# A change to a kernel

A Trainium2 kernel in raw Bass. Each change is traced through the code before it is run; then its result is given, and at the end why.

## The inputs

From the reference program:

~~~python
D_MODEL = 1024
BATCH = 1
SEQ = 512
DEPTH = 1
N_META = 16
CONV_WIDTH = D_MODEL
CONV_KERNEL = 31
RWKV_HEAD = 64
RWKV_HEADS = D_MODEL // RWKV_HEAD
RWKV_WIDTH = RWKV_HEADS * RWKV_HEAD
DECAY_LORA = 64
ICLR_LORA = 64
GATE_LORA = 160
D_FF = 2816
FFN_KERNEL = 3
ALPHA = (2.0 * DEPTH) ** 0.25
BETA = (8.0 * DEPTH) ** -0.25
LN_EPS = 1e-5
GN_EPS = 64e-5
N_RWKV_COLS = 3 * RWKV_WIDTH + DECAY_LORA + ICLR_LORA + GATE_LORA
N_IN = 2 * CONV_WIDTH + N_RWKV_COLS + 2 * D_MODEL
_first_inputs = first_inputs
_narrow_inputs = first_inputs
DEPTH_2 = 2
GRID_W = 64
CTX_LEN = 256
BRANCH_W = 512
NA_HEADS = 8
NA_DH = BRANCH_W // NA_HEADS
NA_WIN_R = 8
NA_WIN_C = 16
DA_HEADS = 4
DA_DH = 64
DA_VD = 2 * DA_DH
DA_QK = DA_HEADS * 2 * DA_DH
GM_GROUPS = 4
GM_CHUNK = 128
GM_GW = BRANCH_W // GM_GROUPS
N_BRANCH = 3
N_EXPERTS = 16
EC_CAPACITY = 2
EXPERT_FF = 1024
Q_BLOCK = 128
ROPE_THETA = 10000.0
ROPE_AXIS = DA_DH // 2
N_MOD = 6
EPS = 1e-6
KV_COLS = sum(KV_SIZES)
def setup_inputs(seed=0):
    out = dict(first_inputs(seed))
    for name, value in second_inputs(seed + 1).items():
        if name != "x":
            out[name + "_2"] = value
    return out
def setup_inputs(seed=0):
    import zlib
    import numpy as np
    out = dict(_drawn_inputs(seed))
    spreads = {}
    factors = {'ctx_2': 4.238,
     'b_ada_2': 6.24,
     'g_norm1_2': 8.0,
     'g_norm2_2': 8.0,
     'na_rpb_2': 8.0,
     'da_lam_q1_2': 8.0,
     'da_lam_k1_2': 8.0,
     'da_lam_q2_2': 8.0,
     'da_lam_k2_2': 39.652,
     'da_subln_g_2': 8.0,
     'gm_ln_g_2': 8.0,
     'gm_ln_b_2': 8.0,
     'gm_b_s_2': 8.0}
    for name, (base, spread) in spreads.items():
        noise = np.random.default_rng([zlib.crc32(name.encode()), seed]).standard_normal(out[name].shape)
        drawn = base * np.exp(spread * noise) if base else spread * noise
        out[name] = jnp.asarray(drawn.astype(out[name].dtype))
    for name, factor in factors.items():
        out[name] = (out[name] * factor).astype(out[name].dtype)
    return out
~~~

## The kernel

This version passes the check below. Parts that the changes do not touch are left out, as marked.

~~~python
from contextlib import ExitStack
import numpy as np
import concourse.bass as bass
from concourse import mybir
F32 = mybir.dt.float32
U32 = mybir.dt.uint32
ALU = mybir.AluOpType
ACT = mybir.ActivationFunctionType
AX = mybir.AxisListType
ds = bass.ds
P = 128
D = 1024
KT = D // P
N_META = 16
SEQ = 512
# ... lines 16 to 19 left out
HD = 64
# ... lines 21 to 29 left out
LN_EPS, GN_EPS, RMS_EPS = 1e-5, 64e-5, 1e-6
EXP_HALF = float(np.exp(-0.5))
SLOT = 4096
# ... lines 33 to 60 left out
CTX = 256
T2 = CTX + SEQ
GRID_W, WIN_R, WIN_C = 64, 8, 16
ROWS2 = SEQ // GRID_W
P_COLS, NEAR = P // ROWS2, 32
N_BAND = (P_COLS + NEAR - 1) * ROWS2
BW = 512
NA_H, DA_H = 8, 4
N_EXP, EXP_FF = 16, 1024
# ... lines 70 to 74 left out
def constants_two():
# ... lines 76 to 83 left out
    for block, start in zip((0, 1, edge), starts):
        column = block * P_COLS + i[:, None] // ROWS2
# ... lines 86 to 118 left out
    tile, slot, used, last, step = 0, 0, [0, 0], [0, 0], 0
# ... lines 120 to 155 left out
def build(nc, I, out):
# ... lines 157 to 162 left out
    A = ctx.enter_context(nc.sbuf_tensor("arena", [P, 53200], F32))
    PS = ctx.enter_context(nc.psum_tensor("psum", [P, 8, BANK], F32))
    def sb(off, n, p0=0, p1=P):
        return A[p0:p1, off:off + n]
    PAR = 0
    IDN, OND, BON, BOM, MSK, LVL = 1024, 1152, 1280, 1408, 1536, 1664
# ... lines 169 to 171 left out
    RING = 2960
    H = RING + 2 * SLOT
# ... lines 174 to 182 left out
    ident, ones_d, ones_h, mean_h = (sb(o, P) for o in (IDN, OND, BON, BOM))
# ... lines 184 to 214 left out
    def pc(name, i=0, p1=P):
        c = col[name] + i
        return A[0:p1, c:c + 1]
    X2 = CS
    HB = X2 + KT * T2
    YA, YB, YC = (HB + KT * T2 + n * 4 * T2 for n in range(3))
    QR, KR, VR = (HB + KT * T2 + (3 + n) * 4 * T2 for n in range(3))
    SCR = VR + 4 * T2
    TAIL = SCR + 6400
    MERGED, GATE = QR, QR + KT * T2
    ROT, O128, WIN = 1280, 1408, 1536
    CNT, TOK = WIN + 3 * NEAR, WIN + 3 * NEAR + 4
    PICK = TOK + SEQ
# ... lines 228 to 230 left out
    OMU = PAR + 940
# ... lines 232 to 266 left out
    def stream(sp, name, src, pre=(), beside=None):
# ... lines 268 to 270 left out
        def one(n, u):
# ... lines 272 to 277 left out
            for dst, ap in src(n, slot[q]):
                sp.dma_start(dst, ap).then_inc(S(f"w_in{q}"), 16)
            if beside:
                beside(n)
        loop(sp, s.slabs, one, straight=beside is not None)
# ... lines 283 to 414 left out
    def first_products(pe, group, x, first):
# ... lines 416 to 419 left out
        for half in range(2):
            for k in range(h):
                pe.wait_ge(*first(half * h + k))
# ... lines 423 to 474 left out
    def seven_copy(act, p, made, dst, cn, free=None, scale=1.0):
# ... lines 476 to 479 left out
        nc.scalar.activation(dst, PS[:, c if made == M5 else a, 0:cn], ACT.Copy, scale=scale).then_inc(S("sv_cp"), 1)
# ... lines 481 to 499 left out
        for dst, cut in pieces:
# ... lines 501 to 506 left out
    def seven_adds(dve, p, parts, quarter, scale=1.0):
# ... lines 508 to 510 left out
        seven_add(dve, b, parts[0], quarter(0, 0), scale).then_inc(S("sv_c"), 1)
        dve.wait_ge(S("sv_pe"), 6 * p.g + M7)
        dve.wait_ge(S("sv_cp"), 3 * p.g + V_DONE)
        seven_add(dve, a, parts[2], quarter(1, 1), scale).then_inc(S("acc_free"), 1)
        dve.wait_ge(S("sv_pe"), 6 * p.g + M3)
        seven_add(dve, c, parts[1], quarter(0, 1), scale).then_inc(S("sv_c"), 1)
    def copy_ahead(act, p, entry, part):
        after, cn, _ = entry
# ... lines 519 to 527 left out
        for dst, cut in quarter(1, 0):
# ... lines 529 to 536 left out
    def at(off, n, p0=0, p1=P):
        return A[p0:p1, off:off + n] if isinstance(off, int) else A[p0:p1, ds(off, n)]
# ... lines 539 to 590 left out
    def ln_act(act, x, xn, t, eps, put, per=1, center=True, pre=()):
# ... lines 592 to 595 left out
        for k in range(KT):
# ... lines 597 to 601 left out
            nc.scalar.activation(at(LNB[0] + k % 2 * t, t), at(src, t), ACT.Square).then_inc(S("ln_sq"), 1)
        act.wait_ge(S("ln_sq_used"), (n + 1) * KT)
        nc.scalar.activation(halves(at(LNB[1], t)), stat(6, t), ACT.Sqrt, bias=sb(eps, 1)).then_inc(S("ln_sd"), 1)
# ... lines 605 to 620 left out
    LNB2 = [SCR + 4096, SCR + 4096 + 2 * T2]
    RMS_C = SCR + 4096 + 2 * T2
    RMS_X = RMS_C + CTX
    X_BANK = 4
    dve_steps = [0]
    def inc(ins, name, n=1, times=1):
        total[name] = total.get(name, 0) + n * times
        return ins.then_inc(S(name), n)
    def wt(eng, name, v):
        eng.wait_ge(S(name), v + base.get(name, 0))
# ... lines 631 to 633 left out
        V = nc.vector
# ... lines 635 to 642 left out
    def rms_mean(pe, bank, sq, cn, k, ready, made):
        wt(pe, ready, k + 1)
        mm = pe.matmul(PS[:, bank, 0:cn], ones_d, at(sq, cn), start=(k == 0), stop=(k == KT - 1))
        if k == KT - 1:
            inc(mm, made)
# ... lines 648 to 659 left out
        nc.scalar.activation(y, y, ACT.Identity, bias=at(MODS[l] + 2 * k + 1, 1), scale=at(SG1 + 2 * k + 1, 1))
# ... lines 661 to 663 left out
        last = l == DEPTH2 - 1
# ... lines 665 to 681 left out
    def layer(l):
        last = l == DEPTH2 - 1
# ... lines 684 to 692 left out
        hb = lambda k: HB + k * T2
        xq = lambda k: X2 + k * T2 + q0
        hq = lambda k: HB + k * T2 + q0
        mod = lambda m, k, v: at(MOD + (m * KT + k) * 2 + v, 1)
        mod8 = lambda m: at(MOD + m * KT * 2, KT * 2).rearrange("p (k v) -> p k v", v=2)
        MOD = MODS[l]
        GMG, GMB, BSR, WS, WST = SCR, SCR + BW, SCR + 2 * BW, SCR + 3 * BW, SCR + 4 * BW
# ... lines 700 to 707 left out
        NA_S = lambda n: H + n % 3 * 2 * BW
        DA_S = lambda n, m: SCR + (n % 3 * 2 + m) * T2
# ... lines 710 to 713 left out
        VSH = YB + 2 * BW
# ... lines 715 to 765 left out
        def near(off, n, q0, cn):
            def quarter(i, c):
                row, start = off + (n + 2 * i) * T2, q0 + c * cn
# ... lines 769 to 771 left out
                pieces = [(at(row + start, own), lambda ap: ap[:, 0:own])] if own else []
# ... lines 773 to 794 left out
        ATT_SCALE = HD ** -0.5
        assert ATT_SCALE == 2.0 ** -3
        n_norm, n_out = 3 + l, 2 + l
        HT = HB + KT * T2
        n_slots = 8 if last else 6
        rings = [RING + q * SLOT for q in (st[f"out{l}"].slot0, 1 - st[f"out{l}"].slot0)]
        ES = [HT, HT + SLOT, *rings] + [HT + n * SLOT for n in range(2, n_slots - 2)]
        STG = HT + 4 * SLOT
        if last:
            GX, XS, HID = ([HB + (2 * n + u) * D for u in range(2)] for n in range(3))
            YE = [H, H + D]
        else:
            GX, GXC, XS, XSC = [HB, HB + D], HB + 2 * D, [HB + 3 * D, HB + 4 * D], [HB + 5 * D, STG]
            HID, YE, YEC = [STG + D, STG + 5 * BW], [STG + 4 * D, STG + 5 * D], [LNB2[0], LNB2[0] + D]
        HIDT = BW if last else BW + CTX
        PTG, PTGC = [PICK + N_EXP, H + 2400], LNB2[0] + 2 * D
        AFF, SEL, WRK, VAL, IDX, MV, SETS = (H + n for n in (0, 224, 256, 768, 832, 864, 896))
        n_sets = 4 if last else 2
        rows_of = lambda n, u: slice(32 * u, 32 * u + 32) if last else slice(64 * u + 32 * n, 64 * u + 32 * n + 32)
        IDF, GTF, COL = H + 288 + 2 * T2, H + 544 + 2 * T2, H + 4160
        ROWS, ROWU, COLU = COL - 16, COL - 32, COL - 64
        n_add = [0, 0] if last else [N_EXP - 2, N_EXP - 4]
        SUMS = HT
# ... lines 818 to 825 stand in the diff
            slabs += [(e + 1, 0, 0), (e + 1, 0, 1), (e, 2, 0), (e, 2, 1), (e + 1, 1, 0), (e + 1, 1, 1)]
# ... lines 827 to 832 stand in the diff
        block.__enter__()
        @block.sync
        def _(sp):
            n_small = 0
            def small(dst, src):
                nonlocal n_small
                n_small += 1
                inc(sp.dma_start(dst, src), "small_in", 16)
            over = lambda row: row.partition_broadcast(P)
            if l:
                wt(sp, "scattered", 0)
# ... lines 844 to 847 left out
            for n, x in enumerate(("q1", "k1", "q2", "k2")):
                small(at(LAM + n * HD, HD), over(I[f"da_lam_{x}_2"][l]))
# ... lines 850 to 861 left out
            for n in range(7):
                dst, c0 = (VR + (2 + n) * BW, n * P_COLS) if n < 4 else (VSH + (n - 4) * BW, WIN_C // 2 + (n - 4) * P_COLS)
# ... lines 864 to 866 left out
            for b in range(3):
                gate0, branch, gate1 = st[f"merge{b}{l}"].loads
                for (q, after), n in ((gate0, 0), (branch, None), (gate1, 1)):
                    sp.wait_ge(S("acc_full"), FULL0 + after)
                    if n is None:
                        dst, ap = slot[q].rearrange("p (k n) -> p k n", k=BW // P), view(I["w_branch_2"][l, b])
                    else:
                        dst, ap = cols(w_in, 8 * BW + b * D)(n, slot[q])[0]
                    sp.dma_start(dst, ap).then_inc(S(f"w_in{q}"), 16)
            def slab(j):
                e, m, half = slabs[j]
                q = j % n_slots
                w = I[("w_e1_2", "w_e3_2", "w_e2_2")[m]][l, e].rearrange("(h p k) n -> p h (k n)", h=2, k=4)
                if j >= n_slots:
                    wt(sp, "slab_used", j - n_slots + 1)
                inc(sp.dma_start(at(ES[q], SLOT), w[:, half, :]), f"expert_in{q}", 16)
# ... lines 883 to 895 left out
                wt(sp, "ht_taken", 2 * n + 2)
                own = n < len(tok) - SEQ // P
                t = n if own else n - (len(tok) - SEQ // P)
                inc(sp.dma_start(h2_dram[own][t * P:t * P + P, :], at(STG + n * D, D)), "h2_out", 16)
            if last:
# ... lines 901 to 906 stand in the diff
            if not last:
                wt(sp, "slab_used", slab_at[N_EXP - 1, 1, 1] + 1)
                wt(sp, "added_x", 16 * n_add[0])
                wt(sp, "added_c", 16 * n_add[1])
                for t in range(T2 // P):
                    own = t < CTX // P
                    row = (t if own else t - CTX // P) * P
                    inc(sp.dma_start(at(SUMS + t * D, D), sum_dram[own][row:row + P, :]), "sums_in", 16)
# ... lines 915 to 924 stand in the diff
            early_q, early_k = of_tokens(EARLY_T, hn), of_tokens(EARLY_T, kn)
            first_products(pe, chase, h7, ln_tile(n_out))
            for n, p in enumerate(v7):
                seven_products(pe, p, of_slab(KR), h7, early_q, 2 * P, near_set, tokens=n, started=p in begun, ahead=ahead_of(p))
            seven_products(pe, u7[0], of_pair(EARLY_S), h7, early_q, hn, near_set, started=u7[0] in begun)
            wt(pe, "small_in", 16 * n_small)
            for g in range(4):
                tr = pe.transpose(PS[:, 4, g * P:g * P + P], at(WS + g * P, P), ident)
            inc(tr, "ws_turned")
            inc(pe.transpose(PS[:, 5, 0:120], A[0:120, RPB:RPB + P], ident[0:120, 0:120]), "rpb_turned")
# ... lines 935 to 969 left out
            def neighbours():
# ... lines 971 to 988 left out
                def turn(n):
# ... lines 990 to 993 left out
                    for h in range(2):
                        for t in range(2 if own else 4):
                            b, c = (4, (2 * h + t) * P) if own else (4 + h, t * P)
                            tr = pe.transpose(PS[:, b, c:c + P], at(NA_S(n) + h * BW + t * P, P), ident)
# ... lines 998 to 1020 left out
            def differences():
# ... lines 1022 to 1035 left out
                def turn(n, part):
# ... lines 1037 to 1043 left out
                    for t in range(4 * part, min(4 * part + 4, DA_KEYS(n) // P)):
                        tr = pe.transpose(PS[:, 6, t % 4 * P:t % 4 * P + P], at(DA_S(n, 0) + t * P, P), ident)
# ... lines 1046 to 1133 left out
            def turn_tokens(m):
                if m >= 4:
                    wt(pe, "ht_taken", m - 3)
                for k in range(4):
                    tr = pe.transpose(PS[:, m % 4, k * P:k * P + P], at(hb(m % 2 * 4 + k) + tok[m // 2] * P, P), ident)
# ... lines 1139 to 1150 left out
            for c in range(SEQ // P):
                tr = pe.transpose(PS[:, 5, c * P:c * P + P], at(SETS + c * P, P), ident)
# ... lines 1153 to 1161 left out
            n_xs, n_xc, n_res = 0, 0, 0
            def gather_banks_free():
                wt(pe, "xs", n_xs)
                if n_xc:
                    wt(pe, "xsc", n_xc)
                if n_res:
                    wt(pe, "moe_res", n_res)
            def turn_rows(src, done, bank=6):
                for k in range(KT):
                    c0 = src + k // 4 * BW
                    tr = pe.transpose(PS[:, bank + k // 4, k % 4 * P:k % 4 * P + P], A[:, c0 + k % 4:c0 + BW:4], ident)
                inc(tr, done)
            def turned_x(m):
                nonlocal n_xs
                gather_banks_free()
                wt(pe, f"gx_in{m % 2}", 16 * (m // 2 + 1))
                turn_rows(GX[m % 2], "gx_turned")
                n_xs += 1
            def turned_c(g):
                nonlocal n_xc
                if g:
                    gather_banks_free()
# ... lines 1184 to 1186 left out
            def scatter(ye, onehot, made, n, cn, beside=None):
                nonlocal n_res
                gather_banks_free()
                wt(pe, made, n + 1)
                for i in range(KT):
                    if i >= 2:
                        wt(pe, "moe_res", n_res + i - 1)
                    inc(pe.matmul(PS[:, 6 + i % 2, 0:cn], at(ye + i * P, P), at(onehot, cn), start=True, stop=True), "scattered")
                    if beside:
                        beside(i)
                n_res += KT
# ... lines 1198 to 1203 stand in the diff
            def turn_sums(tiles, beside=None):
                nonlocal n_res
                gather_banks_free()
                for i in range(KT):
                    if i >= 2:
                        wt(pe, "moe_res", n_res + i - 1)
                    for n, t in enumerate(tiles):
                        tr = pe.transpose(PS[:, 6 + i % 2, n * P:n * P + P], at(SUMS + t * D + i * P, P), ident)
                    inc(tr, "scattered")
                    if beside:
                        beside(i)
                n_res += KT
            def expert_slab(e, m, half):
                j = slab_at[e, m, half]
                wt(pe, f"expert_in{j % n_slots}", 16 * (j // n_slots + 1))
                return at(ES[j % n_slots], SLOT).rearrange("p (k n) -> p k n", k=4)
            def half_product(b, w, half, x, xc, m, groups=0):
                for k in range(4):
                    kk = half * 4 + k
                    for c in range(2):
                        mm = pe.matmul(PS[c * HD:c * HD + HD, b + (m > 0), :], x(kk), w[:, k, c * BW:c * BW + BW],
# ... lines 1225 to 1234 left out
            def up(e, m, half):
# ... lines 1236 to 1242 left out
                half_product(3 * (e % 2), w, half, lambda kk: at(XS[e // 2 % 2] + kk * P + e % 2 * CAP, CAP),
                             lambda kk: at(XSC[e // 4 % 2] + kk * P + e % 4 * CAPC, CAPC), m,
                             groups=e // 4 + 1 if half == 0 and m == 0 else 0)
            def turn_hidden(e):
                b, hid = 3 * (e % 2), HID[e % 2]
                wt(pe, "hid", e + 1)
                for c in range(4):
                    tr = pe.transpose(PS[:, b, c * P:c * P + P], A[:, hid + c:hid + BW:4], ident)
                if not last:
                    for c in range(4):
                        tr = pe.transpose(PS[0:HD, b + 2, c * P:c * P + P], A[:, hid + BW + c:hid + BW + CTX:4], ident)
                inc(tr, "hid_turned")
            def down(e, half):
                if half == 0:
                    wt(pe, "hid_taken", e + 1)
                w = expert_slab(e, 2, half)
                turned = HID[e % 2] + HIDT
                half_product(3 * (e % 2), w, half, lambda kk: at(turned + kk * CAP, CAP),
                             lambda kk: at(turned + BW + kk * CAPC, CAPC), 2)
            wt(pe, "cols", 1)
            turned_x(0)
            if not last:
                turned_c(0)
            for m in range(2):
                for half in range(2):
# ... lines 1268 to 1330 stand in the diff
                for v, (c0, cn) in spans:
                    ins = nc.scalar.activation(at(hb(k) + c0, cn), at(hb(k) + c0, cn), ACT.Identity,
                                               bias=mod(sh, k, v), scale=at(sg + 2 * k + v, 1))
                return ins
            both = [(1, (0, CTX)), (0, (CTX, SEQ))]
            wt(act, "ln_xsum", 0)
            nc.scalar.activation(at(RMS_X, SEQ), PS[:, X_BANK, :], ACT.Sqrt, bias=sb(EPS + 2, 1)).then_inc(S("ln_sd"), 1)
# ... lines 1338 to 1372 left out
            def neighbours():
# ... lines 1374 to 1379 left out
                def power(n):
                    own = na[n][1]
                    wt(act, "na_max", n + 1)
                    for h in range(2):
                        x = at(NA_S(n) + h * BW, CTX if own else BW)
                        inc(nc.scalar.activation(x, PS[:, 2 * (n % 2) + h, 0:CTX] if own else x, ACT.Exp,
                                                 bias=at(cell(n, 0) + h, 1), accum_out=at(cell(n, 1) + h, 1)), "na_e")
# ... lines 1387 to 1412 left out
            def differences():
                def power(n, m):
# ... lines 1415 to 1420 left out
                    inc(nc.scalar.activation(x if da[n][1] else spread(x, 2), src, ACT.Exp, bias=at(cell(n, 0) + m, 1),
                                             accum_out=at(cell(n, 1) + m, 1)), "da_e")
# ... lines 1423 to 1546 left out
            def take_rows(dst, turned, n, done):
                wt(act, turned, n + 1)
                bank = 3 if done == "xsc" and n == 0 else 6
                for k in range(KT):
                    ins = nc.scalar.activation(at(dst + k * P, P), PS[:, bank + k // 4, k % 4 * P:k % 4 * P + P], ACT.Identity,
                                               bias=at(SHIFT + k % 4 * 4 + k // 4 * 2 + (done == "xsc"), 1))
                inc(ins, done)
            def silu_x(e):
                wt(act, "slab_used", slab_at[e, 0, 1] + 1)
                inc(nc.scalar.activation(at(HID[e % 2], BW), PS[:, 3 * (e % 2), :], ACT.Silu), "silu")
            def silu_c(e):
                if not last:
                    wt(act, "slab_used", slab_at[e, 1, 1] + 1)
                    inc(nc.scalar.activation(at(HID[e % 2] + BW, CTX), PS[:, 3 * (e % 2) + 2, 0:CTX], ACT.Silu), "siluc")
            def take_hidden(e):
                b, turned = 3 * (e % 2), HID[e % 2] + HIDT
                wt(act, "hid_turned", e + 1)
                ins = nc.scalar.activation(at(turned, BW).rearrange("p (h c s) -> p c h s", h=2, s=CAP),
                                           PS[:, b, :].rearrange("p (c h s) -> p c h s", c=4, h=2), ACT.Copy)
                if not last:
                    parts = PS[0:HD, b + 2, :].rearrange("p (c h q s) -> p c h q s", c=4, h=2, q=2)
                    for q in range(2):
# ... lines 1569 to 1574 stand in the diff
                wt(act, "slab_used", slab_at[e, 2, 1] + 1)
                if not last:
                    if e < 2:
                        wt(act, "sums_zero", 16 * T2 // P)
                    else:
                        wt(act, "added_x", 16 * min(e - 1, n_add[0] - 1))
                for c in range(2):
                    r = slice(c * HD, c * HD + HD)
                    ins = nc.scalar.activation(at(ye + c * BW, BW, u * HD, u * HD + HD), PS[r, b + 1, :], ACT.Copy,
                                               scale=at(gate, 1, c * HD, c * HD + HD))
                inc(ins, "ye")
                if not last:
                    yec, q = (YEC[e % 2], 0) if e < n_add[1] else (YEC[0], e % 4)
                    if e >= 2:
                        wt(act, "added_c", 16 * min(e - 1, n_add[1] - 1))
                    for c in range(4):
                        r = slice(c * 32, c * 32 + 32)
                        ins = nc.scalar.activation(at(yec + c * CTX, CTX, q * 32, q * 32 + 32),
                                                   PS[r, b + 2, CTX:2 * CTX], ACT.Copy,
                                                   scale=at(gate + 2 * N_EXP, 1, c * 32, c * 32 + 32))
                    inc(ins, "yec")
            take_rows(XS[0], "gx_turned", 0, "xs")
# ... lines 1597 to 1599 left out
            silu_c(0)
            for e in range(N_EXP):
                take_hidden(e)
                if e in turn_x:
                    take_rows(XS[turn_x[e] % 2], "gx_turned", turn_x[e], "xs")
                if e in turn_c:
# ... lines 1606 to 1612 stand in the diff
                for k in range(KT):
                    wt(act, "moe_res", KT + k + 1)
                    inc(nc.scalar.activation(at(hb(k), CTX), at(xk(k), CTX), ACT.Square), "ln_csq")
                ctx_root(act, 0)
                for k in range(KT):
                    wt(act, "moe_res", 3 * KT + k + 1)
                    inc(nc.scalar.activation(at(hb(k) + CTX, SEQ), at(xk(k) + CTX, SEQ), ACT.Square), "ln_xsq")
# ... lines 1620 to 1638 stand in the diff
            if l:
                wt(pool, "scattered", 0)
            if l == 0:
                slab_sums(pool, tt, pool.nop, v7, value_sums(l), (1,))
            pool.wait_ge(*ln_done(n_out))
            inc(pool.dma_start(at(BAND, 2 * N_BAND), I["const2"][:, N_CONST2 + 2 * SEQ:]), "band_in", 16)
# ... lines 1645 to 1682 left out
            if not last:
# ... lines 1684 to 1686 left out
                for kind, n in ((0, SEQ), (1, CTX)):
                    for t in range(0, n, P):
                        inc(pool.dma_start(sum_dram[kind][t:t + P, :], at(YE[0], D)), "sums_zero", 16)
            def add_rows(kind, src, n, column, e, made, done):
# ... lines 1691 to 1693 left out
                inc(pool.indirect_dma_start(out=sum_dram[kind], out_offset=bass.IndirectOffsetOnAxis(
                    ap=at(column, 1, 0, n).bitcast(U32), axis=0), in_=at(src, D, 0, n), in_offset=None, compute_op=ALU.add), done, 16)
            rows_x(turn_x[0])
            for e in range(N_EXP):
# ... lines 1698 to 1703 left out
                    wt(pool, "column_numbers", 1)
                if e < n_add[0]:
                    add_rows(0, YE[e % 2], CAP, COLU + e, e, "ye", "added_x")
                if e < n_add[1]:
                    add_rows(1, YEC[e % 2], CAPC, COLU + N_EXP + e, e, "yec", "added_c")
            if not last:
# ... lines 1710 to 1718 stand in the diff
            step = Step(dve, S("dve_step"))
            step.n = dve_steps[0]
            lam_init = 0.8 - 0.6 * float(np.exp(-0.3 * l))
            step(V.memset(at(RPB, P), 0.0))
            step.done()
            inc(V.memset(at(WR, KT * 32), 0.0), "router_zero")
            dve.wait_ge(S("ln_sd"), n_norm + 1)
            step(V.reciprocal(at(RMS_X, SEQ), at(RMS_X, SEQ)))
            step.done()
            for k in range(KT):
                V.tensor_tensor(at(hb(k) + CTX, SEQ), at(xk(k) + CTX, SEQ), at(RMS_X, SEQ), ALU.mult).then_inc(S("ln_norm"), 1)
# ... lines 1730 to 2092 left out
            for n, (_, _, _, cap, dup) in enumerate(kinds):
                for u in range(n_sets):
                    r = rows_of(n, u)
                    for o, found in ((IDF, A[r, IDX:IDX + per[n]].bitcast(U32)), (GTF, A[r, MV:MV + per[n]])):
                        dst = A[r, o:o + P].rearrange("p (d c) -> p d c", d=dup)[:, :, u * per[n]:(u + 1) * per[n]]
# ... lines 2098 to 2103 left out
            if not last:
                wt(dve, "cols", 1)
                inc(V.tensor_copy(at(COLU, 2 * N_EXP).bitcast(U32).rearrange("p (k e) -> p k e", k=2),
                                  at(COL, 4 * N_EXP).rearrange("p (k e) -> p k e", k=2)[:, :, 0:N_EXP]), "column_numbers")
            def hidden(e):
                b, hid = 3 * (e % 2), HID[e % 2]
                wt(dve, "slab_used", slab_at[e, 1, 1] + 1)
# ... lines 2111 to 2117 left out
            def spread(onehot, row, made, cn):
                inc(V.tensor_scalar(at(onehot, cn), at(TOK, cn), at(ROWS + row, 1), None, ALU.is_equal), made)
            def add_tokens(kind, c0, cn, beside=None):
                nonlocal n_sc
                for i in range(KT):
                    wt(dve, "scattered", n_sc + i + 1)
                    if n_sc:
                        wt(dve, "moe_res", n_sc)
                    x = at(xk(i) + c0, cn)
                    inc(V.scalar_tensor_tensor(out=x, in0=PS[:, 6 + i % 2, 0:cn], scalar=mod(5, i, kind), in1=x,
                                               op0=ALU.mult, op1=ALU.add), "moe_res")
# ... lines 2129 to 2136 stand in the diff
                spread(PTG[0], 0, "spread_x", SEQ)
            hidden(0)
            if not last:
                layer_scalars(step, l + 1)
# ... lines 2141 to 2150 stand in the diff
                for n in range(2):
                    add_tokens(1, 0, CTX)
# ... lines 2153 to 2168 stand in the diff
    ck = lambda k: CS + k * T1
    AW = CONV_K - 1 + T1
    ak = lambda k: A_ + k * AW
    rhs_h = lambda k, c0, cn: at(H + k * HP + 1 + c0, cn)
    N_MIX = 3 + 3 * KT
    lw = [P, P, 32]
# ... lines 2175 to 2181 left out
    ADA_W, ASC, AMT = [BNS, B_], TMP + 2688, TMP + 2944
# ... lines 2183 to 2185 left out
    PST = V_
    LW = T1 + 1
    t_ = [TMP + n * T1 for n in range(8)]
    FREE = RING + (1 - st["lora_up"].slot0) * SLOT
# ... lines 2190 to 2272 left out
    def proj_copies(act, base, n, p):
# ... lines 2274 to 2276 left out
        nc.scalar.activation(proj_half(base, n, 1, 0), PS[:, a, 0:C1], ACT.Copy).then_inc(S("acc_free"), 1)
# ... lines 2278 to 2289 left out
    SUMS = [TMP + 3584, TMP + 3584, DOWN_S[0][0]]
# ... lines 2291 to 2297 left out
    def _(sp):
# ... lines 2299 to 2321 left out
        def ada_slab(t):
# ... lines 2323 to 2327 left out
            dst, ap = cols(view(I["w_ada_2"][l]), 0)(n, at(ADA_W[t % 2], SLOT))[0]
            sp.dma_start(dst, ap).then_inc(S(f"ada_in{t % 2}"), 16)
# ... lines 2330 to 2375 left out
        def ffn_src(n, dst):
            dst = dst.rearrange("p (k h n) -> p k h n", k=KT, h=2)
# ... lines 2378 to 2383 left out
        down = I["ffn_down"][0].rearrange("(k p) n -> p k n", p=P)
# ... lines 2385 to 2408 left out
    def _(pe):
# ... lines 2410 to 2421 left out
        for t in range(n_par):
            tr = pe.transpose(PS[:, t // 4, t % 4 * P:t % 4 * P + P], sb(PST + t * P, P), ident)
        tr.then_inc(S("rows_turned"), 1)
# ... lines 2425 to 2428 left out
        def ada_turn(t):
# ... lines 2430 to 2432 left out
            pe.transpose(PS[:, 4 + t % 2, 0:P], mt[t % 2], ident).then_inc(S("ada_turned"), 1)
# ... lines 2434 to 2694 left out
        for k in range(KT):
            for t in range(2):
                tr = pe.transpose(PS[:, 4 + k // 2, k % 2 * CTX + t * P:k % 2 * CTX + t * P + P],
                                  at(RAW + t * D + k * P, P), ident)
            tr.then_inc(S("ctx_turned"), 1)
# ... lines 2700 to 2711 left out
    def _(act):
        act.nop().then_inc(S("acc_free"), FREE0)
        for k in range(KT):
            b = 2 + k % 2 * 2
            act.wait_ge(S("x_turned"), k + 1)
            nc.scalar.activation(sb(hk(k) + N_META, SEQ), PS[:, b, :], ACT.Copy).then_inc(S("x_taken"), 1)
            nc.scalar.activation(sb(hk(k), N_META), PS[:, b + 1, 0:N_META], ACT.Copy).then_inc(S("x_taken"), 1)
        act.wait_ge(S("rows_turned"), 1)
        n0 = min(n_par, 4) * P
        nc.scalar.activation(sb(PAR, n0), PS[:, 0, 0:n0], ACT.Copy).then_inc(S("par_act"), 1)
        nc.scalar.activation(sb(PAR + n0, n_par * P - n0), PS[:, 1, 0:n_par * P - n0], ACT.Copy).then_inc(S("par_act"), 1)
# ... lines 2723 to 2726 left out
        def glu_copies(p, c21, started=False, ahead=None):
# ... lines 2728 to 2733 left out
            nc.scalar.activation(c21, PS[:, a, 0:C1], ACT.Copy).then_inc(S("acc_free"), 1)
# ... lines 2735 to 2751 left out
        def ada_beside(t):
# ... lines 2753 to 2755 left out
            nc.scalar.activation(mt[t % 2], PS[:, 6 + t % 2, 0:P], ACT.Copy).then_inc(S("ada_taken"), 1)
            if t:
                ada_raw(t - 1)
        def lora_acts():
            act.wait_ge(*taken("lora"))
            nc.scalar.activation(at(LO + 1, T1, 0, HD), at(LO + 1, T1, 0, HD), ACT.Tanh).then_inc(S("lora_act"), 1)
# ... lines 2762 to 2764 left out
        def conv_squares():
            for k in range(KT):
                act.wait_ge(S("cv_cent"), k + 1)
                nc.scalar.activation(at(CVS + k * T1, T1), at(ck(k), T1), ACT.Square).then_inc(S("cv_sq"), 1)
        def conv_act():
            act.wait_ge(S("cv_var"), 1)
            nc.scalar.activation(at(RSTD, T1), at(RSTD, T1), ACT.Sqrt).then_inc(S("cv_sd"), 1)
# ... lines 2772 to 2777 left out
        for n in range(N_MIX):
            r = (st["lora"].tile0 + n) % 2
            act.wait_ge(S("acc_full"), FULL0 + st["lora"].tile0 + n + 1)
            nc.scalar.activation(halves(mix_at(n)), PS[0:mix_rows(n), 2 * r:2 * r + 2, 1:C1 + 1], ACT.Identity,
                                 scale=at(OMU + mix_mu(n), 1, 0, mix_rows(n))).then_inc(S("scaled"), 1)
# ... lines 2783 to 2806 left out
        for i in range(KT):
# ... lines 2808 to 2812 left out
            nc.scalar.activation(at(t_[4], T1), at(t_[2], T1), ACT.Exp, scale=-EXP_HALF).then_inc(S("prep_exp"), 1)
            nc.scalar.activation(at(t_[5], T1), at(t_[2], T1), ACT.Exp, scale=EXP_HALF).then_inc(S("prep_exp"), 1)
            nc.scalar.activation(at(t_[3], T1), at(t_[3], T1), ACT.Exp, scale=-EXP_HALF).then_inc(S("prep_exp"), 1)
            act.wait_ge(S("prep_ssm"), i + 1)
            nc.scalar.activation(at(t_[7], T1), at(t_[7], T1), ACT.Sqrt).then_inc(S("prep_sq"), 1)
# ... lines 2818 to 2820 left out
        def chunk_take(dst, bank, ready, n, done):
            act.wait_ge(S(ready), n + 1)
            nc.scalar.activation(dst, PS[:, bank, :], ACT.Copy).then_inc(S(done), 1)
# ... lines 2824 to 2852 left out
        def gn_square(i):
# ... lines 2854 to 2856 left out
            nc.scalar.activation(at(SQ + i % 2 * T1, T1), at(R_ + i * TP + PADT, T1), ACT.Square).then_inc(S("gn_sq"), 1)
        def gn_root(i):
# ... lines 2859 to 2861 left out
            nc.scalar.activation(halves(at(RSTD, T1)), PS[:, 6:8, 0:C1], ACT.Sqrt, bias=sb(EPS, 1)).then_inc(S("gn_sd"), 1)
        def gn_affine(i):
            y = at(R_ + i * TP + PADT, T1)
            act.wait_ge(S("gn_norm"), i + 1)
            nc.scalar.activation(y, y, ACT.Identity, bias=pc("lnx_b", i), scale=pc("lnx_g", i)).then_inc(S("gn_aff"), 1)
# ... lines 2867 to 2896 left out
        for m, p in enumerate(ffn7):
# ... lines 2898 to 2907 left out
            nc.scalar.activation(up_half(m, 1, 0), PS[:, a, 0:C1], ACT.Copy).then_inc(S("acc_free"), 1)
# ... lines 2909 to 2918 left out
        for n, p in enumerate(down7):
# ... lines 2920 to 2924 left out
            nc.scalar.activation(at(down_out(n, 1), C1), PS[:, a, 0:C1], ACT.Copy).then_inc(S("acc_free"), 1)
# ... lines 2926 to 2938 left out
        for k in range(KT):
# ... lines 2940 to 2943 left out
            nc.scalar.activation(at(LNB[0] + k % 2 * T1, T1), at(hk(k), T1), ACT.Square).then_inc(S("ln_sq"), 1)
        act.wait_ge(S("ln_sq_used"), (n_ln + 1) * KT)
        nc.scalar.activation(halves(at(LNB[1], T1)), stat(6, T1), ACT.Sqrt, bias=sb(EPS + 1, 1)).then_inc(S("ln_sd"), 1)
        for k in range(KT):
            ctx_modulated(act, 0, k)
        for k in range(KT):
            act.wait_ge(S("ln_norm"), n_ln * KT + k + 1)
            inc(nc.scalar.activation(at(HB + k * T2 + CTX, SEQ), at(hk(k) + N_META, SEQ), ACT.Square,
                                     bias=pc("ln2_b", k), scale=pc("ln2_g", k)), "ln_xsq")
        for k in range(N_AFF, KT):
            nc.scalar.activation(at(X2 + k * T2 + CTX, SEQ), at(hk(k) + N_META, SEQ), ACT.Identity,
                                 bias=pc("ln2_b", k), scale=pc("ln2_g", k))
# ... lines 2956 to 2993 left out
    def _(dve):
# ... lines 2995 to 2997 left out
        nc.vector.memset(A[:, H:H + KT * HP].rearrange("p (k t) -> p k t", t=HP)[:, :, 0:1], 0.0).then_inc(S("h_zero"), 1)
# ... lines 2999 to 3077 left out
        V = nc.vector
# ... lines 3079 to 3369 left out
~~~

## The check

Each version is built for the chip and then run in the instruction-level simulator with its race detector on. The run must end, and the outputs must be finite and agree with the reference within bounds. A version can fail by a data race, a semaphore race, a deadlock, NaN or inf, wrong values, a read of memory that it has not written, or a refusal by the build. The simulator fills memory that was never written with NaN and refuses most reads of bytes that still belong to an earlier tile.

## Change 1, to the kernel above

~~~diff
--- before.py
+++ after.py
@@ -818,8 +818,10 @@
         MEAN1, PICKR, SHB, LOGB, MS, RS, SPARE, SHIFT = (LAM + n for n in (0, 32, 64, 96, 128, 136, 144, 152))
         shift4 = at(MOD + 3 * KT * 2, KT * 2).rearrange("p (h a v) -> p a h v", h=2, v=2)
         WIDE = N_EXP + 1
-        FSQ, FLG = HT + SLOT, LNB2[0]
-        FBANK = [0, 1, 3, 4, 6, 7]
+        FSQ, ROW5, ROWG, DIAG5, DIAGG = ES[2], H + 2960, ES[1], H + 2960, ES[1] + D
+        FBANK = [(2, 5), (6, 7), (0, 1), (3, 4)]
+        row_work = {2: (DIAG5, ROW5), N_EXP - 2: (DIAGG, ROWG)} if last else {}
+        YE_LAST = N_EXP - 2 if last else N_EXP
         kinds = [("x", CTX, SEQ, CAP, 2)] + ([] if last else [("c", 0, CTX, CAPC, 4)])
         slabs = [(0, 0, 0), (0, 0, 1), (0, 1, 0), (0, 1, 1)]
         for e in range(N_EXP):
@@ -827,6 +829,7 @@
         slabs = [x for x in slabs if x[0] < N_EXP]
         slab_at = {x: j for j, x in enumerate(slabs)}
         spread_x = {e: e // 2 - 1 for e in range(2, N_EXP, 2)} if last else {}
+        in_pieces = (N_EXP // 2 - 2,) if last else ()
         turn_x = {e: e // 2 + 1 for e in range(0, N_EXP - 2, 2)}
         turn_c = {} if last else {e: (e + 3) // 4 for e in range(1, N_EXP - 4, 4)}
         block = nc.Block()
@@ -901,6 +904,7 @@
                 wt(sp, "router_summed", KT)
                 slab(7)
                 wt(sp, "h2_out", 16 * len(tok))
+                wt(sp, "gx_in0", 16)
                 slab(6)
             for j in range(n_slots, len(slabs)):
                 slab(j)
@@ -915,10 +919,14 @@
                 first_slabs(sp, l + 1)
             if last:
                 for t in range(SEQ // P):
-                    wt(sp, "final", t + 1)
+                    if t < SEQ // P - 1:
+                        wt(sp, "final_x", t + 1)
+                    else:
+                        wt(sp, "final", 1)
+                    inc(sp.dma_start(out[0, t * P:t * P + P, 0:BW], at(HT + t * D, BW)), "out_done", 16)
                     wt(sp, "final_odd", t + 1)
-                    inc(sp.dma_start(out[0, t * P:t * P + P, :], at(HT + t * D, D)), "out_done", 16)
-                wt(sp, "out_done", 16 * SEQ // P)
+                    inc(sp.dma_start(out[0, t * P:t * P + P, BW:D], at(HT + t * D + BW, BW)), "out_done", 16)
+                wt(sp, "out_done", 32 * SEQ // P)
         n_small = 13
         @block.tensor
         def _(pe):
@@ -1198,6 +1206,35 @@
             def scatter_x(m, beside=None):
                 wt(pe, "ye", 2 * m + 2)
                 scatter(YE[m % 2 if last else 0], PTG[m % 2], "spread_x", m if last else 0, SEQ, beside)
+            def scatter_piece(m, i):
+                nonlocal n_res
+                if i == 0:
+                    gather_banks_free()
+                    wt(pe, "ye", 2 * m + 2)
+                    wt(pe, "spread_x", m + 1)
+                else:
+                    wt(pe, "xs", n_xs)
+                if i >= 2:
+                    wt(pe, "moe_res", n_res - 1)
+                inc(pe.matmul(PS[:, 6 + i % 2, :], at(YE[m % 2] + i * P, P), at(PTG[m % 2], SEQ), start=True, stop=True),
+                    "scattered")
+                n_res += 1
+            def pieces_beside(e, *pieces):
+                m = (e - 1) // 2
+                if m in in_pieces:
+                    for i in pieces:
+                        scatter_piece(m, i)
+            def made_rows(n):
+                diag = list(row_work.values())[n][0]
+                if n:
+                    wt(pe, "row_taken", n)
+                wt(pe, "diag", n + 1)
+                for i in range(KT):
+                    mm = pe.matmul(PS[:, 2 + i // 4 * 3, i % 4 * P:i % 4 * P + P], sb(O128, P), at(diag + i * P, P), start=True, stop=True)
+                inc(mm, "rowed")
+            def final_tokens(t, half):
+                for i in range(4):
+                    pe.matmul(PS[:, FBANK[t][half], i * P:i * P + P], at(xq(half * 4 + i) + t * P, P), ident, start=True, stop=False)
             def scatter_c(g):
                 wt(pe, "yec", 4 * g + 4)
                 scatter(YEC[0], PTGC, "spread_c", 0, CTX)
@@ -1268,63 +1305,59 @@
                     up(0, m, half)
             for e in range(N_EXP):
                 ahead = e + 1 < N_EXP
+                odd, even = e if e % 2 else -1, e - 1 if e % 2 == 0 else -1
                 if ahead:
                     up(e + 1, 0, 0)
+                pieces_beside(even, 2)
                 turn_hidden(e)
+                if last and e == N_EXP - 1:
+                    wt(pe, "ye_scaled", 2)
+                    final_tokens(2, 0)
+                    final_tokens(2, 1)
                 if e in turn_x:
                     turned_x(turn_x[e])
                 if e in turn_c:
                     turned_c(turn_c[e])
+                pieces_beside(even, 3)
                 if ahead:
                     up(e + 1, 0, 1)
-                for half in range(2):
-                    down(e, half)
-                if e in spread_x:
+                pieces_beside(even, 4)
+                down(e, 0)
+                pieces_beside(even, 5)
+                if e in row_work:
+                    made_rows(list(row_work).index(e))
+                down(e, 1)
+                pieces_beside(even, 6, 7)
+                if e in spread_x and spread_x[e] not in in_pieces:
                     scatter_x(spread_x[e])
                 if ahead:
                     for half in range(2):
                         up(e + 1, 1, half)
+                        pieces_beside(odd, half)
+                        if last and e == N_EXP - 2:
+                            if half == 0:
+                                wt(pe, "row_taken", 2)
+                                wt(pe, "moe_res", n_res)
+                            final_tokens(half, 0)
+                            final_tokens(half, 1)
             if not last:
                 wt(pe, "sums_in", 16 * T2 // P)
                 turn_sums(range(CTX // P))
                 scatter_c(N_EXP // 4 - 1)
                 turn_sums(range(CTX // P, T2 // P), lambda i: rms_mean(pe, 0, hb(i), CTX, i, "ln_csq", "ln_csum"))
-            def final_sums(half):
-                for g in range(4):
-                    k = half * 4 + g
-                    wt(pe, "final_sq", k + 1)
-                    mm = pe.matmul(PS[32 * g:32 * g + 32, 2, :], at(MEAN1, 32), at(FSQ + k * BW, BW), start=(half == 0), stop=(half == 1))
-                inc(mm, "final_summed")
-            def final_turn(m):
-                wt(pe, "final_x", m % 2 * 2 + 2)
-                wt(pe, "final_x_odd", m % 2 * 2 + 2)
-                if m == 6:
-                    wt(pe, "final", 1)
-                if m == 7:
-                    wt(pe, "final_odd", 1)
-                for k in range(4):
-                    tr = pe.transpose(PS[:, FBANK[m % 6], k * P:k * P + P], at(hq(m % 2 * 4 + k) + m // 2 * P, P), ident)
-                inc(tr, "final_turned")
+            def final_scatter(t, half):
+                wt(pe, "ye_scaled", 3 + half)
+                inc(pe.matmul(PS[:, FBANK[t][half], :], at(PTG[1] + t * P, P), at(YE[1] + half * BW, BW), start=False, stop=True),
+                    "xt_full")
             if last:
-                scatter_x(N_EXP // 2 - 1, lambda i: final_sums(0) if i == 6 else None)
-                final_sums(1)
-                for m in range(2):
-                    final_turn(m)
-                wt(pe, "final_row", 1)
+                final_tokens(3, 0)
+                wt(pe, "ye_scaled", 3)
+                wt(pe, "spread_x", N_EXP // 2)
                 for t in range(SEQ // P):
-                    mm = pe.matmul(PS[:, 5, t:t + 1], at(FLG + t * P, P), at(PICKR + N_EXP, 1), start=True, stop=True)
-                inc(mm, "final_mean")
-                for m in range(2, 2 * SEQ // P):
-                    if m == 4:
-                        wt(pe, "moe_res", n_res)
-                    final_turn(m)
-            else:
-                def square_sum(k):
-                    if k >= 0:
-                        rms_mean(pe, X_BANK, hb(k) + CTX, SEQ, k, "ln_xsq", "ln_xsum")
-                scatter_x(N_EXP // 2 - 1, lambda i: square_sum(i - 2))
-                for k in range(KT - 2, KT):
-                    square_sum(k)
+                    for half in range(2):
+                        final_scatter(t, half)
+                    if t == 0:
+                        final_tokens(3, 1)
         @block.scalar
         def _(act):
             def modulated(sg, sh, k, spans):
@@ -1569,6 +1602,13 @@
                         dst = at(turned + BW, CTX, q * HD, q * HD + HD).rearrange("p (h c s) -> p c h s", h=2, s=CAPC)
                         ins = nc.scalar.activation(dst, parts[:, :, :, q, :], ACT.Copy)
                 inc(ins, "hid_taken")
+            def take_made_rows(e):
+                row = row_work[e][1]
+                wt(act, "rowed", list(row_work).index(e) + 1)
+                wt(act, "slab_used", slab_at[e + 1, 0, 1] + 1)
+                ins = nc.scalar.activation(at(row, BW), PS[:, 2, :], ACT.Copy, scale=float(P))
+                ins = nc.scalar.activation(at(row + BW, BW), PS[:, 5, :], ACT.Copy, scale=float(P))
+                inc(ins, "row_taken")
             def take_ye(e):
                 b, gate = 3 * (e % 2), COL + N_EXP + e
                 ye, u = (YE[e // 2 % 2], e % 2) if last else (YE[e % 2], 0) if e < n_add[0] else (YE[0], e % 2)
@@ -1606,7 +1646,10 @@
                     take_rows(XSC[turn_c[e] % 2], "gc_turned", turn_c[e], "xsc")
                 if e + 1 < N_EXP:
                     silu_x(e + 1)
-                take_ye(e)
+                if e in row_work:
+                    take_made_rows(e)
+                if e < YE_LAST:
+                    take_ye(e)
                 if e + 1 < N_EXP:
                     silu_c(e + 1)
             if not last:
@@ -1620,19 +1663,20 @@
                     ctx_modulated(act, l + 1, k)
             if last:
                 nc.scalar.activation(at(SPARE, 1), ident[:, 0:1], ACT.Sqrt)
-                for k in range(KT):
-                    wt(act, "moe_res", KT * (N_EXP // 2 - 1) + k + 1)
-                    inc(nc.scalar.activation(at(FSQ + k * BW, BW), at(xq(k), SEQ), ACT.Square), "final_sq")
-                    if k % 2:
-                        inc(nc.scalar.activation(at(hq(k), SEQ), at(xq(k), SEQ), ACT.Copy, scale=pc("g_final", k)), "final_x_odd")
-                wt(act, "final_summed", 2)
-                inc(nc.scalar.activation(at(FLG, SEQ), PS[:, 2, :], ACT.Copy), "final_row")
-                wt(act, "final_var", 1)
-                inc(nc.scalar.activation(at(RS, SEQ // P), at(MS, SEQ // P), ACT.Sqrt), "final_sd")
-                wt(act, "final_rstd", 1)
+                wt(act, "slab_used", slab_at[N_EXP - 2, 2, 1] + 1)
                 for t in range(SEQ // P):
-                    wt(act, "final_turned", 2 * t + 1)
-                    inc(nc.scalar.activation(at(HT + t * D, BW), PS[:, FBANK[2 * t % 6], :], ACT.Copy, scale=at(RS + t, 1)), "final")
+                    for half in range(2):
+                        wt(act, "xt_full", 2 * t + half + 1)
+                        inc(nc.scalar.activation(at(FSQ + (2 * t + half) * BW, BW), PS[:, FBANK[t][half], :], ACT.Square,
+                                                 scale=1.0 / 32, accum_out=at(MS + 2 * t + half, 1)), "final_sq")
+                    wt(act, "final_sq", 2 * t + 2)
+                    wt(act, "final_eps", t + 1)
+                    inc(nc.scalar.activation(at(RS + t, 1), at(MS + 2 * t + 1, 1), ACT.Sqrt, bias=at(MS + 2 * t, 1)), "final_sd")
+                t = SEQ // P - 1
+                wt(act, "final_rstd", t + 1)
+                wt(act, "final_g", 2 * t + 1)
+                y = at(HT + t * D, BW)
+                inc(nc.scalar.activation(y, y, ACT.Copy, scale=at(RS + t, 1)), "final")
         @block.gpsimd
         def _(pool):
             tt = nc.gpsimd.tensor_tensor
@@ -1710,9 +1754,11 @@
                 wt(pool, "slab_used", len(slabs))
                 slab_sums(pool, tt, pool.nop, st[f"v{l + 1}"].pairs, value_sums(l + 1))
             if last:
-                for k in range(0, KT, 2):
-                    wt(pool, "moe_res", KT * (N_EXP // 2 - 1) + k + 1)
-                    inc(nc.gpsimd.tensor_scalar(at(hq(k), SEQ), at(xq(k), SEQ), pc("g_final", k), None, ALU.mult), "final_x")
+                for t in range(SEQ // P - 1):
+                    wt(pool, "final_rstd", t + 1)
+                    wt(pool, "final_g", 2 * t + 1)
+                    y = at(HT + t * D, BW)
+                    inc(nc.gpsimd.tensor_scalar(y, y, at(RS + t, 1), None, ALU.mult), "final_x")
         @block.vector
         def _(dve):
             V = nc.vector
@@ -2129,8 +2175,25 @@
                     if beside:
                         beside(i)
                 n_sc += KT
+            def diagonal(n, dst, column):
+                for i in range(KT):
+                    ins = V.tensor_scalar(at(dst + i * P, P), ident, column(i), None, ALU.mult)
+                inc(ins, "diag")
+            def final_diagonal(i):
+                if i == 4:
+                    wt(dve, "slab_used", slab_at[N_EXP - 1, 0, 1] + 1)
+                    diagonal(1, DIAGG, lambda k: pc("g_final", k))
+            def scale_ye(e):
+                wt(dve, "row_taken", 1)
+                wt(dve, "slab_used", slab_at[e, 2, 1] + 1)
+                for c in range(2):
+                    r, u = slice(c * HD, c * HD + HD), e % 2
+                    inc(V.scalar_tensor_tensor(out=at(YE[1] + c * BW, BW, u * HD, u * HD + HD), in0=PS[r, 3 * u + 1, :],
+                                               scalar=at(COL + N_EXP + e, 1, c * HD, c * HD + HD),
+                                               in1=at(ROW5 + c * BW, BW, c * HD, c * HD + HD), op0=ALU.mult, op1=ALU.mult),
+                        "ye_scaled")
             def add_x(m):
-                add_tokens(0, CTX, SEQ)
+                add_tokens(0, CTX, SEQ, final_diagonal if m == N_EXP // 2 - 2 else None)
                 if m + 1 < N_EXP // 2:
                     spread(PTG[(m + 1) % 2], m + 1, "spread_x", SEQ)
             if last:
@@ -2141,10 +2204,14 @@
             for e in range(N_EXP):
                 if e in spread_x:
                     add_x(spread_x[e])
+                if e == N_EXP - 2 and last:
+                    scale_ye(e)
                 if e + 1 < N_EXP:
                     hidden(e + 1)
+                if e == 0 and last:
+                    diagonal(0, DIAG5, lambda k: mod(5, k, 0))
             if last:
-                add_x(N_EXP // 2 - 1)
+                scale_ye(N_EXP - 1)
             else:
                 spread(PTG[1], N_EXP // 2 - 1, "spread_x", SEQ)
                 spread(PTGC, 8 + N_EXP // 4 - 1, "spread_c", CTX)
@@ -2153,16 +2220,27 @@
                 add_tokens(0, CTX, SEQ)
                 ctx_inverse(dve, step)
                 add_tokens(0, CTX, SEQ, ctx_norm)
+            def final_gain(t, half):
+                wt(dve, "xt_full", 2 * t + half + 1)
+                inc(V.tensor_tensor(at(HT + t * D + half * BW, BW), PS[:, FBANK[t][half], :], at(ROWG + half * BW, BW), ALU.mult),
+                    "final_g")
+            def final_scale(t):
+                wt(dve, "final_sd", t + 1)
+                inc(V.reciprocal(at(RS + t, 1), at(RS + t, 1)), "final_rstd")
+                wt(dve, "final_rstd", t + 1)
+                wt(dve, "final_g", 2 * t + 2)
+                y = at(HT + t * D + BW, BW)
+                inc(V.tensor_scalar(y, y, at(RS + t, 1), None, ALU.mult), "final_odd")
             if last:
-                wt(dve, "final_mean", 1)
-                inc(V.tensor_scalar(at(MS, SEQ // P), PS[:, 5, 0:SEQ // P], RMS_EPS, None, ALU.add), "final_var")
-                wt(dve, "final_sd", 1)
-                inc(V.reciprocal(at(RS, SEQ // P), at(RS, SEQ // P)), "final_rstd")
-                wt(dve, "final_rstd", 1)
+                wt(dve, "row_taken", 2)
                 for t in range(SEQ // P):
-                    wt(dve, "final_turned", 2 * t + 2)
-                    inc(V.tensor_scalar(at(HT + t * D + BW, BW), PS[:, FBANK[(2 * t + 1) % 6], :], at(RS + t, 1), None, ALU.mult),
-                        "final_odd")
+                    final_gain(t, 0)
+                    wt(dve, "final_sq", 2 * t + 1)
+                    inc(V.tensor_scalar(at(MS + 2 * t, 1), at(MS + 2 * t, 1), RMS_EPS, None, ALU.add), "final_eps")
+                    if t:
+                        final_scale(t - 1)
+                    final_gain(t, 1)
+                final_scale(SEQ // P - 1)
             dve_steps[0] = step.n
         block.__exit__(None, None, None)
     hk = lambda k: H + k * HP + 1
~~~

### Trace

1. Hunks in order.
 - Constants: FSQ moves to ES[2]; ROW5/DIAG5 at H+2960, ROWG at ES[1], DIAGG at ES[1]+D; FBANK becomes four pairs (2,5),(6,7),(0,1),(3,4); row_work has keys 2 and 14; YE_LAST is 14.
 - in_pieces = (6,).
 - SP: a gx_in0 wait before slab(6); output goes out in halves on final_x, final and final_odd.
 - PE: scatter_piece, made_rows (banks 2, 5) and final_tokens (start=True, start=False follows).
 - PE loop: pieces, rows and tokens interleaved; tail is final_scatter on xt_full.
 - ACT: take_made_rows, take_ye only for e<14, Square with accum_out, per-tile Sqrt, one final scale.
 - Pool: scales half 0 of tiles 0 to 2.
 - DVE: diagonal, scale_ye, final_gain, final_scale.

2. Slab slots. The first four slabs are j=0..3, then six per expert. For e=14: (15,0,0)=88, (15,0,1)=89, (14,2,0)=90, (14,2,1)=91, (15,1,0)=92, (15,1,1)=93; then 94, 95. Slot 1 is last used by j=89. DIAGG and ROWG live there; `slab_used, slab_at[N_EXP-1,0,1]+1` = 90 guards DIAGG, and take_made_rows(14) waits for slab_at[15,0,1]+1 = 90. FSQ in slot 2, last j=90, waits for 92. HT is slot 0, last j=88, written after xt_full. FSQ uses 8*512 = 4096, one slot. All close.

3. H+2960. PTG[1] is H+2400..2912; DIAG5/ROW5 is H+2960..3984; COLU is H+4096. No overlap with YE (H..H+2048). DIAG5 and ROW5 share bytes: DVE writes, `diag`, PE reads, `rowed`, ACT writes the row. The chain orders them. Earlier users of these bytes sit partly in left-out lines.

4. made_rows values: O128 times a diagonal gives column(i)[j]/128 if O128 holds 1/128 (its fill is left out), and `scale=float(P)` restores it. Feature i*128+j lands in bank 2 or 5, columns i%4*128+j, matching the natural c*BW order of the expert output. ROW5 is complete before scale_ye, which waits row_taken 1. Legal: in0 PSUM, in1 SBUF, scalar and in1 both from partition c*64.

5. Pieces, m=6. At e=13: piece 0 waits moe_res 48, ye 14, spread_x 7; ye is incremented for e=0..13, so 14 is reached by take_ye(13), and spread_x by add_x(5)'s spread. Piece 2 (n_res=50) waits moe_res 49, piece 0's consumer, bank 6. Piece 5 (n_res=53) waits 52. DVE's add_x(6) follows in step; at i=4 it waits slab_used 90, and PE ran up(15,0,1) before piece 4. made_rows(1) waits diag 2 after piece 5, and DVE reaches it with piece 4 alone. No cycle.

6. e=14 tail. After up(15,1,0), PE waits row_taken 2 and moe_res 56, then final_tokens(0) into banks 2, 5. ACT's row_taken 2 needs rowed 2 and slab_used 90, both earlier. Then final_tokens(1) goes to banks 6, 7, freed by moe_res 56. At e=15, ye_scaled 2 frees bank 1, and down(14)'s hid_taken 15 already freed bank 0. DVE's scale_ye(14) needs slab_used 92, past. Bank 3 is freed by hid_taken 16; bank 4 by ye_scaled 4, waited in final_scatter(0,1) before final_tokens(3,1). Closed.

7. Does the token group accumulate? `final_tokens` issues, for i in 0..3, `pe.matmul(PS[:, FBANK[t][half], i*P:i*P+P], x, ident, start=True, stop=False)`. For t=0, half=0, bank 2: i=0 writes columns 0..127 and sets their bits. i=1 has start=True again. The Trainium skill's PSUM page states that first_mm clears the written bits over the whole 2 KiB bank on the quadrants written, whichever bytes it writes. M is 128, so all four quadrants. Thus i=1 clears the bits of 0..127 and sets 128..255; i=2 clears those; i=3 leaves only 384..511 set. Data stay, bits do not.

8. Then `final_scatter` does `pe.matmul(PS[:, FBANK[t][half], :], PTG[1]..., YE[1]..., start=False, stop=True)` over all 512 columns. Where the bit is set it adds (384..511); where clear it overwrites (0..383). So columns 0..383 of each half hold only the last expert pair's scattered contribution, with x lost. Could another matmul set those bits in between? For bank 2, nothing else is issued there after final_tokens(0,0) before the scatter; up(15,1,1) writes bank 4, turn_hidden(15) writes bank 3. For bank 3, final_tokens(3,0) has the same four starts. So all eight banks are hit, every run. Tokens not picked by the last two experts get zero there. The group is finite: Square sums with eps stay positive and reciprocal is finite.

9. Could the transposes of passing code excuse it? They share a bank with separate starts, but nothing accumulates onto them, so cleared bits are harmless there. Here accumulation is the purpose.

10. ACT and DVE both wait `xt_full` 2t+half+1 and read the same bank: Square and final_gain. No semaphore orders the two. The same PSUM page says two engines' reads in one bank and quadrant collide on silicon. Both are reads, with no written bytes in dispute; whether the race detector counts reads against reads is not settled by the printed lines. This stays a possible B.

11. Statistics: Square scale 1/32 gives 1/1024. MS+2t gets eps after final_sq 2t+1; Sqrt takes MS+2t+1 with bias MS+2t after final_sq 2t+2 and final_eps t+1. MS spans 8 columns, RS starts at +8. final_sd, final_rstd and final_g (1, 3, 5, 7 for half 0) match. out_done: 8*16 = 128 = 32*4. The Pool touches SBUF only. Closed.

12. SP's gx_in0 wait precedes slab(6) and the slabs after it; no printed line makes the first gather need any of them. The gather's own waits are left out.

13. Weighing: the repeated start=True is certain on every schedule and loses the residual stream in three quarters of the output columns; the shared-bank read is a weaker possibility. The forecast is finite, wrong output values.

Verdict before the run: it gives wrong values (chance of passing: 17 in 100).

### Result

The version deadlocked.

~~~text
DeadlockException: Deadlock detected!
simulate(): machine quiescent with 17 timeline(s) still parked — deadlock:
  core 0 I-21018: parked on SemWait { wait: SyncWait { sync_type: semaphore, id: 189, ant_name: Some("moe_res"), wait_mode: sem_ge_imm, wait_value: Some(25), wait_reg: None }, receive_overhead_ns: 8 }
  core 0 I-23189: parked on SemWait { wait: SyncWait { sync_type: semaphore, id: 188, ant_name: Some("scattered"), wait_mode: sem_ge_imm, wait_value: Some(25), wait_reg: None }, receive_overhead_ns: 11 }
  core 0 I-23228: parked on SemWait { wait: SyncWait { sync_type: semaphore, id: 97, ant_name: Some("barrier_Pool_Activation_PE_DVE_SP_release"), wait_mode: sem_ge_imm, wait_value: Some(1), wait_reg: None }, receive_overhead_ns: 12 }
[cut]
~~~

## Trying a fix

The cut message names no engines. Its 25s fit layer 0, where `last` is false: both `turn_sums` calls and `scatter_c` raise `scattered` by 3*8 = 24. DVE's final `add_tokens(0, CTX, SEQ, ctx_norm)` then asks for 25, and ACT's `ln_xsq` loop asks for `moe_res` 3*KT+1 = 25, which only that DVE call supplies. The change deleted PE's `else` branch holding `scatter_x(N_EXP // 2 - 1, ...)` and `square_sum`, so no product 25 exists and PE likely stands at the barrier. Both belong back on PE, under `else`, since their consumers remain. The repeated start of step 7 is mended too: only `i == 0` may start each bank's token group, otherwise later starts clear the earlier columns' bits before `final_scatter` adds.

~~~diff
--- before.py
+++ after.py
@@ -1235,5 +1235,5 @@
             def final_tokens(t, half):
                 for i in range(4):
-                    pe.matmul(PS[:, FBANK[t][half], i * P:i * P + P], at(xq(half * 4 + i) + t * P, P), ident, start=True, stop=False)
+                    pe.matmul(PS[:, FBANK[t][half], i * P:i * P + P], at(xq(half * 4 + i) + t * P, P), ident, start=(i == 0), stop=False)
             def scatter_c(g):
                 wt(pe, "yec", 4 * g + 4)
@@ -1359,4 +1359,11 @@
                     if t == 0:
                         final_tokens(3, 1)
+            else:
+                def square_sum(k):
+                    if k >= 0:
+                        rms_mean(pe, X_BANK, hb(k) + CTX, SEQ, k, "ln_xsq", "ln_xsum")
+                scatter_x(N_EXP // 2 - 1, lambda i: square_sum(i - 2))
+                for k in range(KT - 2, KT):
+                    square_sum(k)
         @block.scalar
         def _(act):
~~~

The restored branch issues the eight missing products, so `scattered` and `moe_res` reach 32 and `ln_xsum` is raised for the next layer. With one start per bank, the first token product clears all bits, the next three overwrite clear columns, and the scatter adds everywhere. Layer 1 has never run past this point: bytes at `H + 2960` with left-out users and the shared reads of ACT and DVE remain the main risks. Chance of passing: 66 in 100.

The patched version failed with a data race.

~~~text
PsumBankConflict: PSUM bank conflict (core 0): Activation READ(psum) and the earlier DVE READ(psum) both use PSUM bank 2, partitions 0-31, and nothing orders them: the earlier instruction is DVE instruction #2587 and engine Activation is only synchronized with DVE instructions through #2585. Two engines may not access one 2048-byte PSUM bank within the same 32-partition quadrant at the same time, reads included and whether or not their bytes overlap (here partitions 0-127 on DVE and 0-127 on Activation): the bank is one single-ported RAM per partition and the hardware does not arbitrate. On trn2 the NEFF runs to completion and NRT reports TRAINIUM_NC_ERROR_TYPE_PSUM_COLLISION (NRT_EXEC_COMPLETED_WITH_ERR, code 1004), a colliding read can return corrupted data and a colliding Activation or DVE write is mostly dropped; measured for every pairing of a PE write, an Activation read or write and a DVE read or write in one block, clean across quadrants and across banks. Order the two with a semaphore wait, or put them on different banks. (neuron-cc's scheduler fences such pairs, in a pass c
~~~

### A second try, on top of the first

The run shows that the first fault is gone and another one that it hid now shows, the one step 10 left possible. On bank 2, the earlier read is DVE instruction #2587, `final_gain(0, 0)`; the later one is the Activation `Square` of tile 0, half 0. Both wait only for `xt_full` 1, so ACT knows DVE only through #2585, likely the first instruction of `scale_ye(N_EXP - 1)` behind `ye_scaled` 3. The same pair stands on all eight banks of `FBANK`. Each pair needs an order. `final_gain` already raises `final_g` once per half, so a wait by ACT for 2 * t + half + 1 orders every pair. The opposite order would need a further wait in DVE, or its existing waits moved ahead of the reads. The message is cut after its advice.

~~~diff
--- before.py
+++ after.py
@@ -1675,4 +1675,5 @@
                     for half in range(2):
                         wt(act, "xt_full", 2 * t + half + 1)
+                        wt(act, "final_g", 2 * t + half + 1)
                         inc(nc.scalar.activation(at(FSQ + (2 * t + half) * BW, BW), PS[:, FBANK[t][half], :], ACT.Square,
                                                  scale=1.0 / 32, accum_out=at(MS + 2 * t + half, 1)), "final_sq")
~~~

Every `Square` now follows the completed DVE read of its bank. No cycle arises: DVE issues `final_gain(t, 0)` before waiting for `final_sq` 2t+1, and `final_gain(t - 1, 1)` before `final_scale(t - 1)` waits for `final_sd`. Scratch bytes, row values and tail statistics have still not been compared with the reference, so a later fault in left-out lines is the remaining risk. Chance of passing: 80 in 100.

The patched version passed the check.

The run confirms that the restored `else`, the single start per bank and the `final_g` wait together pass; the patched version was not run on a chip. The first patch cures the deadlock and the second orders all eight pairs of reads. The price is the overlap of ACT's `Square` with DVE's `final_gain` on one bank; the `Square` of half 1 now also comes after the DVE work that stands before `final_gain(t, 1)`: the eps addition and, from tile 1 on, `final_scale(t - 1)`. `start=(i == 0)` was tested in no run alone. "names no engines" is false of the barrier's name, which lists all five.

## Why change 1 failed

The rule of the deadlock comes from the code: each wait needs enough increments, in each layer that the code is built for. Before the change, PE's `else` tail supplied the last eight when `last` is false. A chip would hang too (not run); the Trainium skill's hang page names an unsatisfiable set of semaphore waits as a usual cause.

The runs showed a second fault. The Trainium skill's PSUM page says that two engines may not access one bank in the same quadrant at once, two reads included. The old tail was protected by giving ACT the even turns and DVE the odd ones, each from its own bank of `FBANK`; the change made both read every bank.

The repeated `start=True` breaks the same page's rule on clearing a bank's bits. No run isolated it.

The trace in hindsight. Step 1 failed. It lists the PE tail as "tail is final_scatter on xt_full" and never mentions the deleted `else` branch. The later counts were made for `last` alone, although the printed context kept the waits of the other layer.

Steps 7 and 8 found a separate fault, the repeated `start=True` before an accumulating scatter, which the PSUM page supports. The patched version mends it, but the wrong values were never seen in a run. "Every run" in step 8 and the ranking and forecast in step 13 were false, since the deadlock comes in the earlier layer.

Step 10 found the ACT and DVE reads of one bank but left them as "a possible B", although the page it cites counts reads against reads. The first try's run reported exactly that conflict, and the patched version orders the two.

To carry over. When a diff replaces an `if last ... else` tail in code built once per layer, count the increments and waits of each shared semaphore separately for the other branch, including the lines that were deleted. Where two engines access one PSUM bank in the same quadrant, two reads included, look for the wait that orders them.
